# A change to a kernel

A Trainium2 kernel in Tile. Each change is traced through the code before it is run; then its result is given, and at the end why.

## The inputs

From the reference program:

~~~python
D_MODEL = 1024
BATCH = 1
SEQ = 512
DEPTH = 2
N_EVEN = (DEPTH + 1) // 2
N_ODD = DEPTH // 2
RMS_EPS = 1e-6
L2_EPS = 1e-6
D_FF = ((8 * D_MODEL + 3 * 256 - 1) // (3 * 256)) * 256
A_WIDTH = 256
A_CONV = 3
GDN_HEADS = 6
GDN_HEAD_DIM = 128
GDN_WIDTH = GDN_HEADS * GDN_HEAD_DIM
GDN_CONV = 4
GDN_CHUNK = 64
EV_SPLITS = (A_WIDTH, A_WIDTH, A_WIDTH, 3 * GDN_WIDTH, GDN_WIDTH, GDN_HEADS, GDN_HEADS)
EV_IN_COLS = sum(EV_SPLITS)
EV_MIX_WIDTH = A_WIDTH + GDN_WIDTH
RWKV_HEADS = 8
RWKV_HEAD_DIM = 64
RWKV_WIDTH = RWKV_HEADS * RWKV_HEAD_DIM
RWKV_W_LORA = 64
RWKV_A_LORA = 64
RWKV_V_LORA = 32
RWKV_G_LORA = 128
RWKV_LN_EPS = 64e-5
RWKV_SPLITS = (RWKV_WIDTH, RWKV_WIDTH, RWKV_WIDTH, RWKV_W_LORA, RWKV_A_LORA, RWKV_G_LORA)
RWKV_SHIFT_COLS = sum(RWKV_SPLITS)
MLA_HEADS = 8
MLA_NOPE = 64
MLA_ROPE = 32
MLA_V = 64
MLA_QK_DIM = MLA_NOPE + MLA_ROPE
MLA_Q_LORA = 512
MLA_KV_LORA = 256
MLA_WIDTH = MLA_HEADS * MLA_V
MLA_SPLITS = (MLA_Q_LORA, MLA_KV_LORA, MLA_ROPE)
~~~

The reference program's inputs, by name, type and shape:

~~~text
x: float32 [1, 512, 1024]
positions: int32 [1, 512]
norm_mix: float32 [2, 1024]
norm_ffn: float32 [2, 1024]
ffn_w_gu: float32 [2, 1024, 5632]
ffn_w_down: float32 [2, 2816, 1024]
ev_w_in: float32 [1, 1024, 3852]
ev_conv_a: float32 [1, 3, 256]
ev_conv_qkv: float32 [1, 4, 2304]
ev_a_log: float32 [1, 6]
ev_dt_bias: float32 [1, 6]
ev_out_norm: float32 [1, 128]
ev_w_out: float32 [1, 1024, 1024]
od_w_in: float32 [1, 1024, 2592]
od_shift_mu: float32 [1, 1792]
od_w0: float32 [1, 512]
od_w2: float32 [1, 64, 512]
od_a0: float32 [1, 512]
od_a2: float32 [1, 64, 512]
od_g2: float32 [1, 128, 512]
od_k_k: float32 [1, 512]
od_k_a: float32 [1, 512]
od_r_k: float32 [1, 8, 64]
od_lnx_w: float32 [1, 512]
od_lnx_b: float32 [1, 512]
od_vres_w1: float32 [0, 1024, 32]
od_vres_mu: float32 [0, 32]
od_vres_v0: float32 [0, 512]
od_vres_v2: float32 [0, 32, 512]
od_qa_norm: float32 [1, 512]
od_kva_norm: float32 [1, 256]
od_w_uq: float32 [1, 512, 768]
od_w_ukv: float32 [1, 256, 1024]
od_q_ln: float32 [1, 96]
od_k_ln: float32 [1, 96]
od_w_out: float32 [1, 1024, 1024]
~~~

## The kernel

This version passes the check below. Parts that the changes do not touch are left out, as marked.

~~~python
import bisect
import numpy as np
from contextlib import ExitStack
import concourse.bass as bass
import concourse.tile as tile
from concourse import mybir
F32 = mybir.dt.float32
F32R = mybir.dt.float32r
I32 = mybir.dt.int32
AF = mybir.ActivationFunctionType
OP = mybir.AluOpType
AX = mybir.AxisListType
PSUM = bass.MemoryType.PSUM
T = 512
D = 1024
KD = D // 128
# ... lines 17 to 20 left out
class Plan:
# ... lines 22 to 71 left out
    def when(self, ap, write=False, pe=False):
        name, p0, p1, f0, f1 = self.span(ap)
        t = self.base.get(name, 0.0)
        for u in self.uses.get(name, ()):
            if u[0] < p1 and p0 < u[1] and u[2] < f1 and f0 < u[3]:
                t = max(t, 0.0 if pe and u[6] else u[4], u[5] if write else 0.0)
        return t
    def note(self, outs, ins, t, pe=False):
# ... lines 80 to 82 left out
        for ap in ins:
            name, p0, p1, f0, f1 = self.span(ap)
            l = self.uses.setdefault(name, [])
            hit = False
            for u in l:
                if p0 <= u[0] and u[1] <= p1 and f0 <= u[2] and u[3] <= f1:
                    u[5] = max(u[5], t)
                    hit = hit or u[:4] == [p0, p1, f0, f1]
            if not hit:
                l.append([p0, p1, f0, f1, 0.0, t, False])
            self.last[name] = max(self.last.get(name, 0.0), t)
        for ap in outs:
            name, p0, p1, f0, f1 = self.span(ap)
            l = self.uses.setdefault(name, [])
            l[:] = [u for u in l if not (p0 <= u[0] and u[1] <= p1 and f0 <= u[2] and u[3] <= f1)]
            l.append([p0, p1, f0, f1, t, 0.0, pe])
# ... lines 99 to 114 left out
    def clear(self, ps, t):
        t = max(t, self.base.get(ps.tensor.name, 0.0), self.when(ps, True, True))
        for r0, r1, _ in sorted(self.turns(ps)[1]):
# ... lines 118 to 120 left out
    def place_op(self, e, cost, late, outs, ins):
        t = max([self.when(a) for a in ins] + [self.when(a, True) for a in outs])
        turns = [self.turns(a) for a in (*ins, *outs) if a.space == PSUM]
        while True:
            t, i = self.gap(e, t, cost)
            free = max([w[1] for d, _ in turns for w in d if w[0] <= t] +
                       [r[1] for _, d in turns for r in d if r[2] != e and r[0] < t + cost + late and r[1] > t], default=0.0)
# ... lines 128 to 142 left out
    def product(self, load, cost, out, ins, transpose=False):
        ready = max([self.when(out, True, True)] + [self.when(a) + 0.02 for a in ins])
        writes, reads = self.turns(out)
        at = max(ready, self.now)
        for r0, r1, _ in sorted(reads):
            if r0 < at + cost + 0.1 and r1 > at:
                at = ready = r1
        _, p0, p1, _, _ = self.span(out)
        cols = set(range(p0 // 32, (p1 + 31) // 32))
        alone = bool(cols & self.cols)
        if alone:
            start = max(self.now + 0.027 * (len(self.cols) > len(cols)), max(ready, self.started) + load)
            self.cols, self.now = cols, start + cost
        else:
            start = max(self.started + 0.01, max(ready, self.started) + load / 2)
# ... lines 158 to 210 left out
class Core:
# ... lines 212 to 214 left out
    def __init__(self, ctx, tc, I, O, first):
        self.ctx, self.tc, self.nc, self.I, self.O, self.first = ctx, tc, tc.nc, I, O, first
# ... lines 217 to 223 left out
        self.ps = self.pool(ctx, "ps", space=PSUM)
        self.pp, self.banks = None, {}
        self.V, self.A, self.G = (Engine(self, e, n) for e, n in ((self.nc.vector, "V"), (self.nc.scalar, "A"), (self.nc.gpsimd, "G")))
# ... lines 227 to 240 left out
    def nm(self, s):
        self.n += 1
        return f"{s}_{self.n}"
# ... lines 244 to 263 left out
    def dma(self, out, src):
        t = self.plan.op("D", max(0.46, int(np.prod(out.shape)) * 4 / 3.5e5), 2.0, [out], [src])
        self.emit(t, lambda: self.nc.sync.dma_start(out, src))
# ... lines 267 to 273 left out
    def const(self, name):
        return self.tile(self.con, list(self.I[name].shape), F32, "c_" + name)
    def big(self, dt=F32):
        return self.tile(self.mov, [128, KD, T], dt, "big", 4, typed=True)
# ... lines 278 to 280 left out
    def weight(self, src, kt, m):
        n = kt * m
        part = lambda dt=F32R: self.tile(self.low, [128, 512], dt, "w", 12, typed=True)
        out = []
        for a in range(0, n, 512):
            w = min(512, n - a)
            if isinstance(src, tuple):
                hi, lo = part(), part()
                for t, x in zip((hi, lo), src):
                    self.dma(t[:, :w].bitcast(F32), x[:, a:a + w])
            else:
                raw, hi, lo = part(F32), part(), part()
                self.dma(raw[:, :w], src[:, a:a + w])
# ... lines 294 to 345 left out
    def run(self, *streams):
# ... lines 347 to 349 left out
        while self.live:
# ... lines 351 to 372 left out
            w = next(e.gen, self)
# ... lines 374 to 378 left out
        if self.first:
            with self.tc.manual_schedule():
                for _, _, instr in sorted(self.ops, key=lambda o: o[:2]):
# ... lines 382 to 387 left out
    def do(self, stream):
        while True:
            try:
                next(stream)
# ... lines 392 to 423 left out
        return self.tile(pool, [128, T], F32, slot, n, self.nm(tag + "ps"))
# ... lines 425 to 434 left out
    def rel(self, tag="mm"):
        self.held[tag] -= 1
    def mm(self, ps, w, xs, first=True, last=True, late=False):
        n = len(xs)
        if late:
            for i, ((hi, lo), (xh, _)) in enumerate(zip(w, xs)):
# ... lines 441 to 443 left out
            for i, ((hi, _), (_, xl)) in enumerate(zip(w, xs)):
# ... lines 445 to 448 left out
        for i, ((hi, lo), (xh, xl)) in enumerate(zip(w, xs)):
# ... lines 450 to 454 left out
    def narrow(self, w, xs):
        ps = yield from self.take()
        n = sum(map(len, xs))
        i = 0
        for k, x in enumerate(xs):
# ... lines 460 to 463 left out
                i += 1
        return ps
    def project(self, src, xs, kt=KD, m=128, tag="mm", late=False):
        if self.live:
            yield from self.lock()
            w = self.weight(src, kt, m)
            ps = (yield from self.take(tag))[:m]
        else:
            ps = self.bank(tag)[:m]
            w = self.weight(src, kt, m)
        yield from self.mm(ps, w, xs, late=late)
        if self.live:
            self.flying -= 1
        return ps
    def lock(self):
        self.cur.eager = EAGER
        yield lambda: self.flying < self.sets
        self.cur.eager = False
        self.flying += 1
    def norm_begin(self, gain):
        self.gain = gain
        self.sqacc = self.tile(self.act, [128, T], F32, "sqacc")
        self.xh, self.xl = self.big(F32R), self.big(F32R)
        return [(self.xh[:, k], self.xl[:, k]) for k in range(KD)]
    def norm_add(self, k, x, dve=False):
        g = self.gain[:, k:k + 1]
        self.A.activation(self.xh[:, k], x, AF.Copy, scale=g)
        self.V.scalar_tensor_tensor(self.xl[:, k], x, g, self.xh[:, k], op0=OP.mult, op1=OP.subtract)
        sq = self.x2k() if k else self.sqacc
        if dve:
            self.V.tensor_tensor(sq, x, x, op=OP.mult)
        else:
            self.A.activation(sq, x, AF.Square)
        if k:
            self.G.tensor_tensor(self.sqacc, sq, self.sqacc, op=OP.add)
    def norm_sum(self, ps):
        for c in range(4):
            self.matmul(ps[:, c:c + 1], self.sqacc[:, c * 128:(c + 1) * 128], self.ones[:, :1], start=True, stop=True)
        self.norm_col(ps[:, 0:4])
    def norm_col(self, sums):
        self.col = col = self.tile(self.act, [128, 8], F32, "rscol", 2)
        self.V.tensor_scalar(col[:, 4:8], sums, 1.0 / D, EPS, op0=OP.mult, op1=OP.add)
        self.G.tensor_tensor(col[:, 0:4], col[:, 4:8], self.mhalf[:, 0:1].to_broadcast([128, 4]), op=OP.pow)
    def norm_end(self, tag):
        if self.live:
            yield self.sqacc
        ps = (yield from self.take(tag)) if self.live else self.bank(tag)
        self.norm_sum(ps)
        return (yield from self.norm_rows(ps, tag))
    def norm_rows(self, ps, tag):
        yield self.col
        for c in range(4):
            self.matmul(ps[:, c * 128:(c + 1) * 128], self.col[:, c:c + 1].to_broadcast([128, 128]), self.ident, start=True, stop=True)
        rs = self.tile(self.act, [128, T], F32, "rs")
        self.A.activation(rs, ps, AF.Copy)
        if self.live:
            self.rel(tag)
        return rs, self.col
    def ffn(self, fp, l, xs, xres, more, done):
        I, V, A = self.I, self.V, self.A
        half, ring = KF // 2, KD + 5
        hid = [[t[:, k] for k in range(KD)] for t in (self.big(F32R), self.big(F32R))]
        for part, t in zip(hid, more):
            part += [t[:, k] for k in range(ring - KD)]
        split = self.splits(fp) if l == 0 else iter(())
        for f0 in (0, half):
            hs = []
            for f in range(f0, f0 + half):
                pg = self.do(self.project(I["w_gu"][l, 2 * f], xs, tag="mf"))
                pu = self.do(self.project(I["w_gu"][l, 2 * f + 1], xs, tag="mf"))
                if f == 0:
                    rs, _ = self.do(self.norm_end("mm"))
                g, u, h = self.x2k(), self.x2k(), self.x2k()
                V.tensor_tensor(g, pg, rs[:], op=OP.mult)
                A.activation(g, g, AF.Silu)
                V.tensor_tensor(u, pu, rs[:], op=OP.mult)
                V.tensor_tensor(h, g, u, op=OP.mult)
                hi, lo = (part[f % ring] for part in hid)
                A.activation(hi, h, AF.Copy)
                V.tensor_tensor(lo, h, hi, op=OP.subtract)
                hs.append((hi, lo))
                next(split, None)
            for c in range(KD):
                next(split, None)
                ps = self.bank("mf")
                for a, b in ((0, 8), (8, half)):
                    w = self.weight(I["w_down"][l, c][:, (f0 + a) * 128:(f0 + b) * 128], b - a, 128)
                    self.do(self.mm(ps, w, hs[a:b], first=a == 0, last=b == half))
                V.tensor_tensor(xres[:, c], ps, xres[:, c], op=OP.add)
                if f0:
                    done(c, xres[:, c])
    def even(self, gain, consts):
        tc, I, ident = self.tc, self.I, self.ident
        H, N, U = 6, 4, 24
        self.SLACK, self.plan.LEVEL = 0.52, 0.5
        self.plan.AHEAD = 0.5
        V, A, G, E, PE = self.V, self.A, self.G, self.E, self
        with ExitStack() as ctx:
            gp = self.pool(ctx, "gdn")
            self.phase(ctx, "gdn", mx=3, sc=4)
            take, rel = self.take, self.rel
            def tl(shape, tag, dt=F32, bufs=1):
                return self.tile(gp, [128] + shape, dt, tag, bufs)
            tmp = self.x2k
            def cst(name):
                src = I[name]
                consts[name] = t = tl(list(src.shape)[1:], name)
                return t
            cw, cwa, onorm = cst("conv_qkv"), cst("conv_a"), cst("out_norm")
            alog, dtb = cst("a_log"), cst("dt_bias")
            incl, negm = cst("incl"), cst("negm")
            c24 = lambda tag: tl([H, N], tag)
            beta, g, sp, gx = c24("beta"), c24("g"), c24("sp"), c24("gx")
            betaf, gf = (t.rearrange("p h n -> p (h n)") for t in (beta, g))
            gc, gl = tl([U], "gc"), tl([U], "gl")
            neg_eg, e_gl, e_kd = tl([U], "neg_eg"), tl([U], "e_gl"), tl([U], "e_kd")
            ssk, ssq = tl([U], "ssk"), tl([U], "ssq")
            R, rinv, r2b, br, brk = (tl([U], x) for x in ("R", "rinv", "r2b", "br", "brk"))
            kT, qT = tl([H, T], "kT"), tl([H, T], "qT")
            rv = tl([H, N, 128], "rv")
            L0, dm = tl([U, 128], "L0"), tl([U, 128], "dm")
            so = tl([H, N], "so")
            ssq3 = ssq.rearrange("p (h n) -> p h n", n=N)
            blk = lambda n: slice(n * 128, (n + 1) * 128)
            rs = oT = yh = yl = None
            zs, done = {}, set()
            ready = lambda *k: lambda: all(x in done for x in k)
            decays = ready(*(("d", h) for h in range(H)))
            x = self.big()
            xh, xl = self.big(F32R), self.big(F32R)
            xs = [(xh[:, k], xl[:, k]) for k in range(KD)]
            sqs = []
            self.fed = 0
            def feed():
                for k in range(KD):
                    self.dma(x[:, k], I["xT"][k])
                    yield None
                    self.copy(xh[:, k], x[:, k], gain[:, k:k + 1])
                    V.scalar_tensor_tensor(xl[:, k], x[:, k], gain[:, k:k + 1], xh[:, k], op0=OP.mult, op1=OP.subtract)
                    sqs.append(tmp())
                    self.square(sqs[k], x[:, k])
                    self.fed = k + 1
                    yield (lambda: self.flying > k // 4) if k in (1, 5) else None
                self.fed = KF
                for name, t in consts.items():
                    self.dma(t, I[name])
                G.tensor_scalar(cw, cw, 0.5, None, op0=OP.mult)
                done.add("fed")
            def norm():
                nonlocal rs
                p = yield from take("mx")
                for k in range(KD):
                    yield lambda: len(sqs) > k
                    yield sqs[k]
                    for n in range(N):
                        PE.matmul(p[32 * n:32 * n + 32, 0:128], self.ones[:, 0:32], sqs[k][:, blk(n)], start=k == 0, stop=k == KD - 1)
                yield ready("fed")
                self.copy(sqs[0][:, 0:128], p[:, 0:128])
                yield sqs[0][:, 0:128]
                PE.transpose(p[:, 128:256], sqs[0][:, 0:128], ident)
                self.norm_col(p[:, 128:256:32])
                rs, _ = yield from self.norm_rows(p, "mx")
                done.add("rs")
            def gates():
                wb = tmp()[:, 0:256]
                self.dma(wb, I["w_ba"])
                w3 = wb.rearrange("p (k c) -> p k c", c=32)
                V.tensor_tensor(w3, w3, gain[:, :, None].to_broadcast([128, KD, 32]), op=OP.mult)
                ps = yield from self.narrow(wb, [(x[:, k],) for k in range(KD)])
                done.add("ba")
                yield ready("rs")
# ... lines 635 to 665 left out
            def decay(h):
                yield ready("g")
# ... lines 668 to 678 left out
            def conv(j):
# ... lines 680 to 683 left out
                ps = yield from self.project(I["w_ev"][j], xs, tag=tag)
                yield ready("rs")
# ... lines 686 to 704 left out
            def keys(h):
# ... lines 706 to 711 left out
                yield ready(("d", h))
# ... lines 713 to 729 left out
            def inverses():
                nonlocal oT, yh
                yield ready(*(("k", h) for h in range(H)))
                yield from self.invert(L0)
                yield None
                oT, yh = self.big(), self.big(F32R)
# ... lines 736 to 766 left out
            def scan(h):
                yield ready("inv", ("v", h), ("q", h))
                S = None
                for n in range(N):
# ... lines 771 to 779 left out
                    if n < N - 1:
                        PE.transpose(p[:, 256:384], kT[:, h, blk(n)], ident)
                        kt = tl([128], "kt", bufs=8)
                        self.copy(kt, p[:, 256:384])
# ... lines 784 to 787 left out
                    if n < N - 1:
                        V.tensor_scalar(vk, p[:, 128:256], brk[:, u:u + 1], None, op0=OP.mult)
                        yield vk, self.clear(p)
                        PE.matmul(p[:, 256:384], kt, vk, start=True, stop=True)
# ... lines 792 to 807 left out
                yield ready(("z", h), *(("o", h, n) for n in range(N)))
                E.tensor_tensor(oT[:, h], oT[:, h], zs[h], op=OP.mult)
                split(h)
# ... lines 811 to 816 left out
            def split(k):
                self.copy(yh[:, k], oT[:, k])
                done.add(("y", k))
            def low():
                nonlocal yl
                yield ready("inv", *(("px", i) for i in range(H + 2)))
                yl = self.big(F32R)
                for k in (6, 7, 0, 1, 2, 3, 4, 5):
                    yield ready(("y", k))
                    E.tensor_tensor(yl[:, k], oT[:, k], yh[:, k], op=OP.subtract)
            def zgate(h):
                ps = yield from self.project(I["w_ev"][18 + h], xs)
# ... lines 829 to 832 left out
                if h >= 4:
                    yield ready(("y", h - 4))
# ... lines 835 to 837 left out
            def convs(j):
                t = []
                for i in (26, 28, 24):
                    ps = yield from self.project(I["w_ev"][i + j], xs)
# ... lines 842 to 854 left out
                split(H + j)
# ... lines 856 to 860 left out
            streams += [kinds[s[0]](int(s[1])) for s in "z0 z1 v0 q0 v1 q1 z2 z3 v2 q2 v3 q3 v4 q4 v5 q5 c0 c1 z4 z5".split()]
            self.run(*streams)
        return [(yh[:, k], yl[:, k]) for k in range(KD)]
    def invert(self, L):
        V, A, G, E, PE = self.V, self.A, self.G, self.E, self
        U = 24
        b1, b2 = self.big(), self.big()
        d, nt, x, tmp = (b1[:, 2 * i:2 * i + 2].rearrange("p k t -> p (k t)").rearrange("p (a b) -> p a b", b=32) for i in range(4))
# ... lines 869 to 943 left out
    def rope_tables(self):
        I, V, A = self.I, self.V, self.A
        pi = self.x2k(I32)
        pos = I["pos"]
        self.dma(pi, bass.AP(tensor=pos.tensor, offset=pos.offset, ap=[[0, 128], [1, T]]))
        invf = self.const("invf")
        self.dma(invf, I["invf"])
# ... lines 951 to 976 left out
    def invert64(self, L, mem):
        V, A, G, E, PE = self.V, self.A, self.G, self.E, self
        d, nt, x, tmp = (mem[:, 1024 * i:1024 * i + 1024].rearrange("p (a b) -> p a b", b=32) for i in range(4))
# ... lines 980 to 1036 left out
    def odd(self, xs, old, out):
        tc, I, ident = self.tc, self.I, self.ident
        V, A, G, E, PE = self.V, self.A, self.G, self.E, self
        CW = -0.5 * float(np.exp(np.float64(-0.5)))
        with ExitStack() as ctx:
# ... lines 1042 to 1045 left out
            w_od, w_uq, w_ukv, w_oo = (self.ahead[n] for n in ("w_od", "w_uq", "w_ukv", "w_oo"))
# ... lines 1047 to 1053 left out
            def cst(name, tag=None):
                return tl(list(I[name].shape)[1:], tag or name)
# ... lines 1056 to 1062 left out
            def constants():
                for t, n in ((mu, "od_mu"), (vec, "od_vec"), (lora, "lora"), (scan0, "scan0")):
                    self.dma(t, I[n])
                blocks = tmp()[:, 0:128]
                self.dma(sel32, I["sel"][:, 128:320])
                self.dma(blocks, I["sel"][:, 0:128])
# ... lines 1069 to 1082 left out
            ready = lambda *k: lambda: all(x in done for x in k)
# ... lines 1084 to 1087 left out
            def shifted(i, out, ps=None, tag="mm"):
                if ps is None:
                    ps = yield from self.project(w_od[i], xs, tag=tag)
                    yield ready("rs")
# ... lines 1092 to 1097 left out
            def head():
                nonlocal rs, rscol, maskg, t3
                ps = yield from self.project(w_od[0], xs)
                yield ready("const")
                rs, rscol = yield from self.norm_end("mx")
                yield None
                maskg, t3 = (self.tile(self.act, [128, 128], F32, "diag", 2) for _ in range(2))
                t3 = t3.rearrange("p (n c) -> p n c", c=32)
                self.dma(maskg, I["maskg"])
# ... lines 1107 to 1117 left out
            def lowrank(i0, nt, g0, dst, out):
                acc = tmp()
                for t in range(nt):
                    ps = yield from self.project(w_od[i0 + t], xs)
# ... lines 1122 to 1139 left out
            def kv_in():
                yield ready("rs", "rope")
                gk, gkn = cst("gk"), cst("gkn")
                gq.append(cst("gq"))
                for t, n in ((gk, "gk"), (gkn, "gkn"), (gq[0], "gq")):
                    self.dma(t, I[n])
# ... lines 1146 to 1151 left out
                self.dma(wk, I["w_kr"])
                ps = yield from self.narrow(wk, xs)
# ... lines 1154 to 1163 left out
                t1, t2 = (tmp()[:, 0:128].rearrange("p (n c) -> p n c", c=32) for _ in range(2))
# ... lines 1165 to 1176 left out
            def kv_up():
                yield ready("kv")
# ... lines 1179 to 1191 left out
                for n in range(4):
# ... lines 1193 to 1210 left out
                    def turn(khs, s, n):
                        for h0, kh in zip((0, 4), khs):
# ... lines 1213 to 1218 left out
                            self.dma(kd[h0:h0 + 4, :, s].rearrange("h d t -> d h t"), k[0:96].rearrange("p (h t) -> p h t", t=128))
# ... lines 1220 to 1222 left out
                yield ready("qp")
# ... lines 1224 to 1230 left out
            def q_in():
                yield lambda: gq
                yield ready(*(("r", j) for j in range(4)))
# ... lines 1234 to 1237 left out
            def q_up():
                yield ready(("c", 14))
                ropes, sqs = [], []
                pq = yield from take("po")
                def sums():
# ... lines 1243 to 1251 left out
                    yield ready("cq")
# ... lines 1253 to 1259 left out
                for t in range(6):
                    ps = yield from self.project(w_uq[t], cq, kt=4)
# ... lines 1262 to 1266 left out
                    if t < 4:
                        for i in range(2):
                            self.dma(qd[2 * t + i, 0:64], r[64 * i:64 * i + 64])
# ... lines 1270 to 1276 left out
                for i, op in ((0, OP.subtract), (1, OP.add)):
# ... lines 1278 to 1281 left out
                    self.dma(qd[:, 64 + 16 * i:80 + 16 * i], u1)
            half = (slice(0, 64), slice(64, 128))
            ar, bk, Es, Ws, ths, kfs = ({} for _ in range(6))
            vtok = tl([4, 2, 4, 64], "vtok")
            pcol = tl([8, 4], "pcol")
            def decay(j):
                yield ready("wa", *((("k", j - 2),) if j > 1 else ()))
# ... lines 1289 to 1308 left out
            def keys(j):
                ps = yield from self.project(w_od[2 + j], xs)
                yield ready("rs", ("w", j))
# ... lines 1312 to 1354 left out
            def rest(j):
                yield ready(("k", j))
# ... lines 1357 to 1361 left out
            def values(j):
                yield ready(("r", j))
# ... lines 1364 to 1375 left out
                self.dma(bvd[j], bv)
# ... lines 1377 to 1388 left out
            def products(j):
                yield ready(("b", j), ("r", j))
# ... lines 1391 to 1407 left out
            def inverse():
                yield ready(*(("l", j) for j in range(4)))
# ... lines 1410 to 1412 left out
                yh.append(self.big(F32R))
                yl.append(self.big(F32R))
                done.add("out")
            def chain():
                yield ready("inv", *(("v", j) for j in range(4)))
# ... lines 1418 to 1445 left out
                    E.tensor_tensor(y3, y3, st[:, 0:8, None].to_broadcast([128, 8, 64]), op=OP.subtract)
                    sq = tmp()
                    self.square(sq, yt)
                    V.tensor_reduce(st[:, 8:16], sq.rearrange("p (h d) -> p h d", d=64), axis=AX.X, op=OP.add)
                    V.tensor_scalar(st[:, 8:16], st[:, 8:16], 1.0 / 64, 64e-5, op0=OP.mult, op1=OP.add)
                    pow_(st[:, 8:16], [128, 8])
                    E.tensor_tensor(y3, y3, st[:, 8:16, None].to_broadcast([128, 8, 64]), op=OP.mult)
                    yield yt
                    pz = yield from take("pb")
                    for j in range(4):
                        PE.transpose(pz[:, blk(j)], yt[:, blk(j)], ident)
                    for j in range(4):
                        z = zs[j][:, 64 * n - 64:64 * n + 64]
                        for b, out, x in ((half[0], slice(0, 128), slice(0, 128)), (half[1], *half), (half[1], *half[::-1])):
                            self.affine(z[b, out], pz[b, blk(j)][:, x], lw_[b, j:j + 1], lb_[b, j:j + 1])
                    rel("pb")
                    done.add(("y", n))
                nxt = yield from ahead(0)
                for n in range(8):
                    H, Hn = Hs[n % 2], Hs[(n + 1) % 2]
                    bt, w = nxt
                    yield w, self.clear(pu)
                    for h, (j, i) in enumerate(heads):
                        PE.matmul(pu[half[1 - i], c64_(j)], Lh(j, i)[half[i], n, 0:64], w[half[i], i, c64_(j)], start=h < 2, stop=n == 0 and h > 5)
                    if n > 0:
                        yield H, self.clear(pu)
                        for h, (j, i) in enumerate(heads):
                            PE.matmul(pu[half[1 - i], c64_(j)], ar[j][half[i], n, 0], H[half[i], j], start=False, stop=h > 5)
                    V.tensor_copy(rhs, pu[:, 0:256])
                    if 0 < n < 7:
                        E.tensor_tensor(Hn, H, pcol[:, n, :, None].to_broadcast([128, 4, 64]), op=OP.mult)
                    yield rhs, self.clear(pu)
                    for j, i in heads:
                        PE.matmul(pu[half[1 - i], 256 + 64 * j:320 + 64 * j], Lh(j, i)[half[1 - i], n, 0:64], rhs[half[1 - i], c64_(j)], start=True, stop=True)
                    for i in range(2):
                        self.copy(w[half[1 - i], i], pu[half[1 - i], 256:512], -1.0)
                    if n < 7:
                        nxt = yield from ahead(n + 1)
                    if n < 7:
                        yield w, bt, self.clear(pq)
                        for j, i in heads:
                            PE.matmul(pq[half[i], c64_(j)], bt[:, 128 * j + 64 * i:128 * j + 64 * i + 64], w[:, i, c64_(j)], start=True, stop=True)
                        q = pq[:, 0:256].rearrange("p (j v) -> p j v", v=64)
                        if n == 0:
                            V.tensor_copy(Hn, q)
                        else:
                            V.tensor_tensor(Hn, Hn, q, op=OP.add)
                    yield w, self.clear(py)
                    o = (half[n % 2], half[1 - n % 2])
                    if n > 0:
                        for h, (j, i) in enumerate(heads):
                            PE.matmul(py[o[i], c64_(2 * j + i)], ar[j][half[i], n, 1], H[half[i], j], start=h < 2, stop=False)
                    for h, (j, i) in enumerate(heads):
                        PE.matmul(py[o[i], c64_(2 * j + i)], Lh(j, i)[:, n, 64:128], w[:, i, c64_(j)], start=n == 0 and h < 2, stop=h > 5)
                    if n % 2:
                        yt = tmp()
                        self.copy(yt, py)
                        self.spawn(group_norm(n, yt))
                for _ in range(3):
                    rel("p")
                self.banks.update(mx=2, po=2, p=0, qk=2)
                for j in range(4):
                    bv = tmp()
                    self.dma(bv, bvd[j])
                    yield ready("out", *(("y", n) for n in (1, 3, 5, 7)))
                    E.tensor_tensor(bv, bv, zs[j], op=OP.add)
                    pg = yield from take("mx")
                    PE.matmul(pg, g2[0][:, blk(j)], gd, start=True, stop=True)
                    V.tensor_tensor(bv, bv, pg, op=OP.mult)
                    rel("mx")
                    self.copy(yh[0][:, j], bv)
                    E.tensor_tensor(yl[0][:, j], bv, yh[0][:, j], op=OP.subtract)
                done.add("rec")
            def early():
                yield ready("rec")
                ys = [(yh[0][:, k], yl[0][:, k]) for k in range(4)]
                for c in range(KD):
                    x = tmp()
                    self.dma(x, old[c])
                    ps = yield from self.project(w_oo[c], ys, kt=4)
# ... lines 1526 to 1531 stand in the diff
                g2.append(cst("g2", "c1"))
                self.dma(g2[0], I["g2"])
            def ropes():
                yield ready(*(("w", j) for j in range(4)))
                yield from self.rope_turn()
                done.add("rope")
            yh, yl = [], []
            def attention():
                yield ready("q", "vt", *(("kh", n) for n in range(4)), *(("w", j) for j in range(4)))
                maska = cst("maska", "c0")
                self.dma(maska, I["maska"])
                flying = []
                def item(hp, n, qk, po):
                    s, w = blk(n), (n + 1) * 128
                    sms = []
                    for i in range(2):
                        yield qk[i]
                        p = yield from take("qk")
                        PE.matmul(p[:, 0:w], qk[i][0][0:96, s], qk[i][1][0:96, 0:w], start=True, stop=True)
                        h, sm = 2 * hp + i, self.x2k(full=True)
                        mx = sm[:, T:]
                        V.tensor_tensor_reduce(sm[:, 0:w], p[:, 0:w], maska[:, 384 - 128 * n:512], 1.0, -3e38, OP.add, OP.max, mx[:, 0:1])
                        rel("qk")
                        V.tensor_tensor(mx[:, 1:2], mx[:, 0:1], nrq[:, n, h:h + 1], op=OP.mult)
                        A.activation(sm[:, 0:w], sm[:, 0:w], AF.Exp, scale=rq[:, n, h:h + 1], bias=mx[:, 1:2], accum_out=mx[:, 2:3])
                        V.reciprocal(mx[:, 3:4], mx[:, 2:3])
                        if n < 3:
                            G.tensor_scalar(sm[:, w:w + 128], ident, mx[:, 3:4], None, op0=OP.mult)
                        else:
                            V.tensor_scalar(sm[:, 0:w], sm[:, 0:w], mx[:, 3:4], None, op0=OP.mult)
                        sms.append(sm)
                    for sm in sms:
                        yield sm
                        pt = yield from take("mx")
                        for m in range(n + 1):
                            if n < 3:
                                PE.matmul(pt[:, blk(m)], sm[:, blk(m)], sm[:, w:w + 128], start=True, stop=True)
                            else:
                                PE.transpose(pt[:, blk(m)], sm[:, blk(m)], ident)
                        self.copy(sm[:, 0:w], pt[:, 0:w])
                        rel("mx")
                    yield sms
                    for m in range(n + 1):
                        for i, b in enumerate(half):
                            h = 2 * hp + i
                            PE.matmul(po[b, s], vt[m][:, 64 * h:64 * h + 64], sms[i][:, blk(m)], start=m == 0, stop=m == n)
                    flying.pop()
                    left[hp] -= 1
                    last = left[hp] == 0
                    yield ready("out") if last else None
                    if last:
# ... lines 1583 to 1588 stand in the diff
                    qk = []
                    for h in (2 * hp, 2 * hp + 1):
                        yield None
                        qk.append((f(), f()))
                        self.dma(qk[-1][0][0:96], qd[h])
                        self.dma(qk[-1][1][0:96], kd[h])
                    for n in range(4):
                        yield lambda: len(flying) < 4
                        flying.append(0)
                        self.spawn(item(hp, n, qk, po))
# ... lines 1599 to 1605 stand in the diff
    r = np.arange(128)
    sel = np.zeros((128, 320), np.float32)
    sel[:, :128] = r[:, None] // 64 == r[None, :] // 64
    for t in range(6):
        sel[r, 128 + 32 * t + (2 * t + r // 64 if t < 4 else r // 16)] = 1
    incl = (r[:, None] <= r[None, :]).astype(np.float32)
    return {
        "ident": np.eye(128, dtype=np.float32),
        "ones": np.ones((128, 128), np.float32),
        "stack": np.tile(np.eye(32, dtype=np.float32), (4, 1)),
        "mhalf": np.full((128, 1), -0.5, np.float32),
        "incl": incl,
        "invf": np.tile((10000.0 ** (-np.arange(0, 32, 2, dtype=np.float32) / np.float32(32))).astype(np.float32), 8).reshape(128, 1),
        "sel": sel,
        "maskg": np.where(r[None, :] < 64, r[:, None] % 64 < r[None, :] % 64, r[:, None] % 64 <= r[None, :] % 64).astype(np.float32),
        "scan0": np.ascontiguousarray(np.broadcast_to((np.arange(T) % 64 != 0).astype(np.float32), (128, T))),
        "maska": np.concatenate([np.zeros((128, 384), np.float32), np.where(r[None, :] > r[:, None], -1e30, 0.0).astype(np.float32)], axis=1),
        "negm": np.where(incl > 0, 0.0, -1e30).astype(np.float32),
    }
def layout(i):
    c = np.ascontiguousarray
    rep = lambda a: c(np.broadcast_to(a, (128,) + a.shape))
    o = {}
    x = np.asarray(i["x"])
    o["xT"] = c(x[0].T.reshape(KD, 128, T))
    for n in ("norm_mix", "norm_ffn"):
        a = np.asarray(i[n])
        o[n] = c(a.reshape(2, KD, 128).transpose(2, 0, 1).reshape(128, 2 * KD))
    a = np.asarray(i["ffn_w_gu"])
    o["w_gu"] = c(a.reshape(2, KD, 128, 2, KF, 128).transpose(0, 4, 3, 2, 1, 5).reshape(2, 2 * KF, 128, KD * 128))
    a = np.asarray(i["ffn_w_down"])
    o["w_down"] = c(a.reshape(2, KF, 128, KD, 128).transpose(0, 3, 2, 1, 4).reshape(2, KD, 128, KF * 128))
    w = np.asarray(i["ev_w_in"])[0]
    ab, ac, ah, q, k, v, z, ba = np.split(w, [256, 512, 768, 1536, 2304, 3072, 3840], axis=1)
    o["w_ev"] = lay_cols(np.concatenate([k, q, v, z, ab, ac, ah], axis=1), 30)
    o["w_ba"] = c(np.pad(ba.reshape(KD, 128, 12), ((0, 0), (0, 0), (0, 20))).transpose(1, 0, 2).reshape(128, 256))
    a = np.asarray(i["ev_conv_qkv"])[0].reshape(4, 3, 6, 128)[:, [1, 0, 2]]
    o["conv_qkv"] = c(a.transpose(3, 1, 2, 0).reshape(128, 72))
    o["conv_a"] = c(np.asarray(i["ev_conv_a"])[0].reshape(3, 2, 128).transpose(2, 1, 0).reshape(128, 6))
    o["out_norm"] = c(np.asarray(i["ev_out_norm"])[0].reshape(128, 1))
    o["a_log"] = rep(np.asarray(i["ev_a_log"])[0])
    o["dt_bias"] = rep(np.asarray(i["ev_dt_bias"])[0])
    o["w_eo"] = lay_cols(np.concatenate([np.asarray(i["ev_w_out"])[0][256:], np.asarray(i["ev_w_out"])[0][:256]]), 8)
    w = np.asarray(i["od_w_in"])[0]
    mu = np.asarray(i["od_shift_mu"])[0]
    r_, k_, v_, wd, ad, gd, cq, ckv, kr = (slice(a, b) for a, b in zip((0, 512, 1024, 1536, 1600, 1664, 1792, 2304, 2560), (512, 1024, 1536, 1600, 1664, 1792, 2304, 2560, 2592)))
    cols = [wd, ad, gd, k_, r_, v_]
    o["w_od"] = lay_cols(np.concatenate([w[:, s] for s in cols + [cq, ckv]], axis=1), 20)
    o["w_kr"] = c(w[:, kr].reshape(KD, 128, 32).transpose(1, 0, 2).reshape(128, 256))
    o["od_mu"] = c(np.concatenate([mu[s] for s in cols]).reshape(14, 128).T)
    vec = [np.asarray(i["od_" + n])[0].reshape(512) for n in ("w0", "a0", "k_k", "k_a", "r_k", "lnx_w", "lnx_b")]
    o["od_vec"] = c(np.stack(vec).reshape(28, 128).T)
    o["lora"] = c(np.concatenate([np.asarray(i["od_w2"])[0], np.asarray(i["od_a2"])[0]]))
    o["g2"] = c(np.asarray(i["od_g2"])[0])
    qa, kva, ql, kl = (np.asarray(i["od_" + n])[0] for n in ("qa_norm", "kva_norm", "q_ln", "k_ln"))
    o["gq"] = c(np.concatenate([qa.reshape(4, 128), kva.reshape(2, 128), np.tile(ql[:64], 8).reshape(4, 128),
                                np.tile(ql[64:80], 8)[None], np.tile(ql[80:96], 8)[None]]).T)
    o["gkn"] = c(np.tile(kl[:64], 8).reshape(4, 128).T)
    o["gk"] = rep(kl[64:96])
    h = np.arange(8)[:, None] * 96
    perm = np.concatenate([(h + np.arange(a, b)[None]).reshape(-1) for a, b in ((0, 64), (64, 80), (80, 96))])
    u = np.asarray(i["od_w_uq"])[0][:, perm]
    o["w_uq"] = c(u.reshape(4, 128, 6, 128).transpose(2, 1, 0, 3).reshape(6, 128, 512))
    u = np.asarray(i["od_w_ukv"])[0].reshape(2, 128, 8, 2, 64)
    o["w_ukv"] = c(u.transpose(3, 1, 0, 2, 4).reshape(2, 128, 1024))
    u = np.asarray(i["od_w_out"])[0]
    o["w_oo"] = lay_cols(np.concatenate([u[512:], u[:512]]), 8)
    o["pos"] = c(np.asarray(i["positions"]).reshape(1, T))
    return o
def build(tc, I, O):
    program(tc, I, O, program(tc, I, O, None))
def program(tc, I, O, first):
    with ExitStack() as ctx:
        c = Core(ctx, tc, I, O, first)
# ... lines 1680 to 1686 stand in the diff
        def mixer_out(fp, l, w, ys, old):
            more = [c.tile(fp, [128, 5, T], F32R, "hid", 2) for _ in range(2)]
            xres = c.tile(fp, [128, KD, T], F32, "xres")
            xs = c.norm_begin(gf[:, KD * l:KD * l + KD])
            for k in range(KD):
                ps = c.do(c.project(w[k], ys, kt=len(ys), tag="mf", late=k < 2))
                x = c.tile(fp, [128, T], F32, "xold", 2)
                c.dma(x, old[k])
                c.V.tensor_tensor(xres[:, k], ps, x, op=OP.add)
                c.norm_add(k, xres[:, k])
            return xres, xs, more
        gm, c.ident, c.ones, c.mhalf, c.stack, gf = (c.const(n) for n in ("norm_mix", "ident", "ones", "mhalf", "stack", "norm_ffn"))
        c.dma(gm, I["norm_mix"])
        c.G.memset(c.ones, 1.0)
        c.A.activation(c.mhalf, c.ones[:, 0:1], AF.Copy, scale=-0.5)
        ys = c.even(gm[:, 0:KD], {"ident": c.ident, "stack": c.stack, "norm_ffn": gf})
        with ExitStack() as fx:
            fp = c.pool(fx, "ffn0")
            c.phase(fx, "ffn0", mf=6)
            xres, xs, more = mixer_out(fp, 0, I["w_eo"], ys, I["xT"])
            c.rope_tables()
            nxt = []
            def done(k, x):
                if k == 0:
                    nxt.append(c.norm_begin(gm[:, KD:2 * KD]))
                c.norm_add(k, x)
                c.dma(resid[k], x)
            c.ffn(fp, 0, xs, xres, more, done)
        xs = nxt[0]
        ys = c.odd(xs, resid, part)
# ... lines 1717 to 1723 stand in the diff
    import concourse.bacc as bacc
    from concourse.bass_utils import run_bass_kernel_spmd as _run
    arrays = {**layout(inputs), **shape_constants()}
    nc = bacc.Bacc("TRN2", target_bir_lowering=False, num_devices=1)
    I = {n: nc.dram_tensor("in_" + n, a.shape, mybir.dt.from_np(a.dtype), kind="ExternalInput").ap() for n, a in arrays.items()}
    O = {"outT": nc.dram_tensor("out_0", (KD, 128, T), F32, kind="ExternalOutput").ap()}
    with tile.TileContext(nc, schedule_with_timeline_sim=True) as tc:
        build(tc, I, O)
    r = _run(nc, [{"in_" + n: a for n, a in arrays.items()}], core_ids=[0])
    return np.ascontiguousarray(r.results[0]["out_0"].reshape(D, T).T)[None]
~~~

## The check

Each version is built for the chip and then run in the instruction-level simulator with its race detector on. The run must end, and the outputs must be finite and agree with the reference within bounds. A version can fail by a data race, a semaphore race, a deadlock, NaN or inf, wrong values, a read of memory that it has not written, or a refusal by the build. The simulator fills memory that was never written with NaN and refuses most reads of bytes that still belong to an earlier tile. Tile gives a tile its slot at its first write; tiles of one tag take their slots in the order in which the code first writes them, while other ready work may be reordered; a deadlock over slots is found when the kernel is built.

## Change 1, to the kernel above

~~~diff
--- before.py
+++ after.py
@@ -1526,6 +1526,15 @@
                     V.tensor_tensor(x, ps, x, op=OP.add)
                     rel()
                     self.dma(out[c], x)
+                yield ready(("att", 0), ("att", 1))
+                ys = [(yh[0][:, k], yl[0][:, k]) for k in (4, 5)]
+                for c in range(KD):
+                    x = tmp()
+                    self.dma(x, out[c])
+                    ps = yield from self.project(w_oo[KD + c], ys, kt=2)
+                    V.tensor_tensor(x, ps, x, op=OP.add)
+                    rel()
+                    self.dma(out[c], x)
             g2, zs = [], []
             def gate_weights():
                 yield ready(*(("w", j) for j in range(4)))
@@ -1583,6 +1592,7 @@
                         self.copy(yh[0][:, 4 + hp], po)
                         V.tensor_tensor(yl[0][:, 4 + hp], po, yh[0][:, 4 + hp], op=OP.subtract)
                         rel("po")
+                        done.add(("att", hp))
                 left = [4] * 4
                 for hp in range(4):
                     po = yield from take("po")
@@ -1599,7 +1609,7 @@
             self.run(constants(), chain(), inverse(), head(), *(products(j) for j in range(4)),
                      *(prep(j) for j in range(4)), *(values(j) for j in range(4)), gate_weights(), ropes(), kv_in(), q_in(), kv_up(), gd_in(), q_up(), attention(), early())
         self.sets = 2
-        return [(yh[0][:, k], yl[0][:, k]) for k in range(4, 8)]
+        return [(yh[0][:, k], yl[0][:, k]) for k in (6, 7)]
 def lay_cols(w, n):
     return np.ascontiguousarray(w.reshape(KD, 128, n, 128).transpose(2, 1, 0, 3).reshape(n, 128, KD * 128))
 def shape_constants():
@@ -1680,7 +1690,7 @@
         resid, part = (c.dr.tile([KD, 128, T], F32, name=n) for n in ("resid", "part"))
         c.ahead = {}
         for n, srcs in (("w_od", [I["w_od"][i] for i in range(20)]), ("w_ukv", [I["w_ukv"][i] for i in range(2)]),
-                        ("w_uq", [I["w_uq"][i] for i in range(6)]), ("w_oo", [I["w_oo"][i][:, 512:1024] for i in range(KD)])):
+                        ("w_uq", [I["w_uq"][i] for i in range(6)]), ("w_oo", [I["w_oo"][i][:, 512:1024] for i in range(KD)] + [I["w_oo"][i][:, 0:256] for i in range(KD)])):
             to = [tuple(c.dr.tile([128, x.shape[1]], F32, name=f"{n}{p}{i}") for p in "hl") for i, x in enumerate(srcs)]
             c.ahead[n] = to
             c.parts += zip(srcs, to)
@@ -1717,7 +1727,7 @@
         with ExitStack() as fx:
             fp = c.pool(fx, "ffn1")
             c.phase(fx, "ffn1", mf=6)
-            xres, xs, more = mixer_out(fp, 1, [I["w_oo"][k][:, 0:512] for k in range(KD)], ys, part)
+            xres, xs, more = mixer_out(fp, 1, [I["w_oo"][k][:, 256:512] for k in range(KD)], ys, part)
             c.ffn(fp, 1, xs, xres, more, lambda k, x: c.dma(O["outT"][k], x))
     return c
 def kernel(**inputs):
~~~

### Trace

1. The diff, hunk by hunk.
- `early()`: after its eight-trip loop it waits for `("att", 0)` and `("att", 1)`. It then runs eight more trips of reload `out[c]`, project with `w_oo[KD + c]` (`kt=2`), add, `rel()`, store. Touched: the `tmp` ring, tag "w", bank tag "mm", and DRAM `part`.
- `item()`: `done.add(("att", hp))` after `rel("po")`.
- `odd` returns blocks 6 and 7 instead of 4 to 7.
- `c.ahead["w_oo"]`: eight more sources `I["w_oo"][i][:, 0:256]`, so eight more pairs of DRAM tiles and eight more entries in `c.parts`.
- `mixer_out` of layer 1 takes columns 256:512.

2. Is the algebra preserved? `o["w_oo"] = lay_cols(np.concatenate([u[512:], u[:512]]), 8)` puts the 1024 input rows into eight blocks of 128 columns. Blocks 0 to 3 hold u[512:], paired in the old code with `yh[0][:, 4..7]`; blocks 4 to 7 hold u[:512], paired with 0..3. The new tiles hold columns 0:256, blocks 0 and 1, paired with k = 4, 5, which `self.copy(yh[0][:, 4 + hp], po)` writes for hp 0 and 1. The last product takes columns 256:512, blocks 2 and 3, with k = 6, 7. Each block is used exactly once.

3. Index and shapes. `w_oo[KD + c]` for c = 0, 3, 7 is entry 8, 11, 15 of a list of sixteen. Each DRAM tile is `[128, x.shape[1]]` = [128, 256]. In `weight`, n = 2 * 128 = 256, so one trip with a = 0, w = 256, and `x[:, 0:256]` is inside the tile. In `mixer_out`, `kt=len(ys)` becomes 2 and the source is 256 wide. The names run `w_ooh0` to `w_ool15`, all distinct. The shapes close.

4. Are `yh` and `yl` blocks 4 and 5 written before the new matmuls? `done.add(("att", hp))` stands after the copy, the subtract and `rel("po")`, in the `if last:` branch. For hp = 0, `left[0]` falls from 4 to 0 over the four items, so the key appears once. The generators reach the writes first, the plan times a reader after the writes it has noted, `run` issues the instructions sorted by that time, and Tile then adds the RAW waits. `yh[0]` exists because the last item waits `ready("out")`.

5. Can the new wait deadlock? At `yield ready(("att", 0), ("att", 1))`, `early` holds no bank and no lock: each `project` ends with `self.flying -= 1` and each trip with `rel()`. `attention` waits for nothing that `early` adds, and needs only "out" from `inverse`. The wait closes a chain in one direction only.

6. The reload. First-pass trip c ends with `self.dma(out[c], x)`; the second pass does `self.dma(x, out[c])` into a new `tmp()` tile. DMA queue order alone would not order these, as the Trainium skill's DMA page states; a completion wait is needed. `out` is `part`, a tile from `c.dr`, so Tile tracks the store-to-load RAW and the later load-to-store WAR. `mixer_out` reads `part` afterwards under the same tracking. No race appears here.

7. Operands: the V add reads one PSUM tensor and one SBUF tensor and writes SBUF, the same form as `V.tensor_tensor(x, ps, x, op=OP.add)` in the first pass. VectorE may take one PSUM tensor input, and here it takes one.

8. Who writes the new DRAM tiles? They are filled only through `c.parts += zip(srcs, to)`, consumed by `split = self.splits(fp) if l == 0 else iter(())` in `ffn`. So how many steps does `ffn` give that generator? KF = D_FF / 128: (8192 + 767) // 768 = 11, times 256 = 2816, so KF = 22 and half = 11. One `next(split, None)` stands in each f trip: 2 * 11 = 22. One stands in each c trip: 2 * 8 = 16. Total 38.

9. The number of parts. Before: 20 (`w_od`) + 2 (`w_ukv`) + 6 (`w_uq`) + 8 (`w_oo`) = 36, which fits in 38 with two steps to spare. After: 20 + 2 + 6 + 16 = 44, which does not fit in 38 if one step splits one part. `ffn` is printed to its end, and no loop drains `split` after the last c trip. The generator is a local of `ffn`, so what it has not done is dropped on return.

10. The body of `splits` is among the lines left out, so its work per step is not shown. With two whole parts per step, 36 parts would need 18 steps and the 22 in the f loop would be enough; the additional `next` in the c loop would have no purpose. In 512-column pieces the old count is 40 + 4 + 6 + 8 = 58, over 38, so one such piece per step cannot have served the passing kernel. One part per step matches the printed structure best, though pieces in larger groups are not excluded.

11. On that reading, a trip through the steps: step 1 takes `w_od` 0, step 20 `w_od` 19, steps 21 and 22 `w_ukv`, steps 23 to 28 `w_uq`, steps 29 to 36 old `w_oo` 0 to 7, steps 37 and 38 `w_oo` 8 and 9. Entries 10 to 15 are never written. If the generator loads in one step and stores in a later one, 8 or 9 may be missing too.

12. The consumer: `early` trips c = 2 to 7 do `self.dma(t[:, :w].bitcast(F32), x[:, a:a + w])` from `w_oo[10]` to `w_oo[15]`. No statement in the printed code writes those DRAM tiles otherwise. A tile read with no first write has no contents, and Tile has no producer to wait on. The read is of unwritten memory, found at the build or as NaN in the simulator.

13. The remaining places. The dropped blocks 4 and 5 of the return value have no other reader in the printed code. `late=k < 2` with two inputs only changes `n`. Those close.

14. Weighing. Algebra, order and slots hold. The one serious fault is the split budget: 44 parts against 38 undrained steps, certain on every schedule if one step serves one part. The unseen body of `splits` leaves a chance of a pass. The forecast is a read of weight tiles that nothing wrote, met before any numerical comparison.

Verdict before the run: it reads memory that it has not written, or goes out of bounds (chance of passing: 27 in 100).

### Result

The version produced NaN or inf.

~~~text
NonfiniteError: w_ooh10_2824 has 32768 nan elements, 100%
~~~

## Trying a fix

Steps 9 to 12 already found this fault: 44 parts meet 38 calls of `next(split, None)`. `w_ooh10` is the first entry past 37 and 38, and 32768 is 128 * 256, the whole tile. The repair must finish `split` inside `ffn`, whatever the count of parts.

~~~diff
--- before.py
+++ after.py
@@ -553,4 +553,6 @@
                 if f0:
                     done(c, xres[:, c])
+        for _ in split:
+            pass
     def even(self, gain, consts):
         tc, I, ident = self.tc, self.I, self.ident
~~~

The loop after the last c trip runs the remaining steps while `fp` is still open, so entries 10 to 15 are written before `odd` reads them; for l = 1 the iterator is empty. The same tags serve, so no new space is expected. The remaining risk is the left-out body of `splits`, and a bank conflict in the second pass of `early`, which the NaN may have hidden. A pass is likelier than not. Chance of passing: 84 in 100.

The patched version passed the check.

The pass confirms that finishing `split` before `ffn` returns fills the tiles that `early` reads; the patched version was not run on a chip. The patch cures the fault and keeps the whole change. The last parts are asked for only after the last `c` trip; where the plan then places their instructions is not shown. That the same tags serve was a guess at the left-out body of `splits`.

## Why change 1 failed

The deciding rule, as the message and the passing run bear it out, is that a generator which fills tiles must be advanced through the part that fills a tile before a reader of that tile is emitted. It follows from Python's generators: what is not asked for is never emitted, so Tile has no write to order the read after. The NaN fill comes from the simulator.

Before the change, 36 parts against 38 steps left no part unasked for, on the reading of one part per step. On a chip (not run) entries 10 to 15 would also hold no weights, so the product would use whatever DRAM contained.

The trace in hindsight. Steps 8, 9 and 12 decided it, and their counts hold: 38 steps against 44 parts, with entry 10 first reached at c = 2.

Steps 10 and 11 rested on the left-out body of `splits`. The first empty tile named is the one that one part per step predicts, which supports that reading. It does not support step 11's side case that 8 or 9 might be missing too. Step 12 left open whether the build or the simulator would object; it came out as NaN. The patched version passed, so the check met no second fault behind this one.

To carry over. When a change adds entries to a list that a generator works off in slices, count the `next` calls at every call site against the new length, and check whether anything drains the remainder before its readers are emitted.
